# A change to a kernel

A Trainium2 kernel in Tile. Each change is traced through the code before it is run; then its result is given, and at the end why.

## The inputs

From the reference program:

~~~python
D_MODEL = 1024
BATCH = 1
SEQ = 1024
DEPTH = 1
SSM_HEADS = 16
SSM_HEAD_DIM = 64
SSM_WIDTH = SSM_HEADS * SSM_HEAD_DIM
SSM_GROUPS = 2
SSM_STATE = 128
CONV_WIDTH = 4
CHUNK = 128
CONV_DIM = SSM_WIDTH + 2 * SSM_GROUPS * SSM_STATE
ATT_HEADS = 16
ATT_HEAD_DIM = 64
ATT_WIDTH = ATT_HEADS * ATT_HEAD_DIM
Q_BLOCK = 128
MIX_WIDTH = SSM_WIDTH + ATT_WIDTH
D_FF = 4 * D_MODEL
SPLITS = [SSM_WIDTH,
          SSM_WIDTH + CONV_DIM,
          SSM_WIDTH + CONV_DIM + SSM_HEADS,
          SSM_WIDTH + CONV_DIM + SSM_HEADS + ATT_WIDTH,
          SSM_WIDTH + CONV_DIM + SSM_HEADS + 2 * ATT_WIDTH,
          SSM_WIDTH + CONV_DIM + SSM_HEADS + 3 * ATT_WIDTH]
IN_COLS = SPLITS[-1] + ATT_HEADS
DEEPNORM_ALPHA = (2.0 * DEPTH) ** 0.25
DEEPNORM_BETA = (8.0 * DEPTH) ** -0.25
LN_EPS = 1e-5
RMS_EPS = 1e-5
kernel_name = "hymba_ssd_fox_deepnorm_adaln"
_drawn_inputs = setup_inputs
def setup_inputs(seed: int = 0) -> dict:
    key = jax.random.key(seed)
    ks = jax.random.split(key, 24)
    f32 = jnp.float32
    nrm = lambda k, shape, s: jax.random.normal(k, shape, f32) * s
    dt0 = jnp.exp(jax.random.uniform(ks[6], (DEPTH, SSM_HEADS), f32,
                                     np.log(1e-3).astype(np.float32), np.log(1e-1).astype(np.float32)))
    return {
        "x": nrm(ks[0], (BATCH, SEQ, D_MODEL), 1.0),
        "c": nrm(ks[1], (BATCH, D_MODEL), 1.0),
        "w_ada": nrm(ks[2], (DEPTH, D_MODEL, 6 * D_MODEL), 0.5 * D_MODEL ** -0.5),
        "b_ada": nrm(ks[3], (DEPTH, 6 * D_MODEL), 0.01),
        "w_in": nrm(ks[4], (DEPTH, D_MODEL, IN_COLS), D_MODEL ** -0.5),
        "conv_w": nrm(ks[5], (DEPTH, CONV_WIDTH, CONV_DIM), CONV_WIDTH ** -0.5),
        "conv_b": nrm(ks[7], (DEPTH, CONV_DIM), 0.01),
        "dt_bias": dt0 + jnp.log(-jnp.expm1(-dt0)),
        "a_log": jnp.log(jax.random.uniform(ks[8], (DEPTH, SSM_HEADS), f32, 1.0, 16.0)),
        "d_skip": 1.0 + nrm(ks[9], (DEPTH, SSM_HEADS), 0.1),
        "ssm_norm_w": 1.0 + nrm(ks[10], (DEPTH, SSM_WIDTH), 0.05),
        "f_bias": jax.random.uniform(ks[11], (DEPTH, ATT_HEADS), f32, 1.0, 4.0),
        "attn_norm_w": 1.0 + nrm(ks[12], (DEPTH, ATT_WIDTH), 0.05),
        "w_out": nrm(ks[13], (DEPTH, MIX_WIDTH, D_MODEL), DEEPNORM_BETA * MIX_WIDTH ** -0.5),
        "ln1_g": 1.0 + nrm(ks[14], (DEPTH, D_MODEL), 0.05),
        "ln1_b": nrm(ks[15], (DEPTH, D_MODEL), 0.01),
        "w_ff_in": nrm(ks[16], (DEPTH, D_MODEL, D_FF), D_MODEL ** -0.5),
        "w_ff_out": nrm(ks[17], (DEPTH, D_FF, D_MODEL), DEEPNORM_BETA * D_FF ** -0.5),
        "ln2_g": 1.0 + nrm(ks[18], (DEPTH, D_MODEL), 0.05),
        "ln2_b": nrm(ks[19], (DEPTH, D_MODEL), 0.01),
    }
def setup_inputs(seed=0):
    import zlib
    import numpy as np
    out = dict(_drawn_inputs(seed))
    spreads = {}
    factors = {'b_ada': 3.593,
     'conv_b': 8.0,
     'ssm_norm_w': 3.402,
     'attn_norm_w': 3.369,
     'ln1_b': 5.587,
     'ln2_b': 5.694}
    for name, (base, spread) in spreads.items():
        noise = np.random.default_rng([zlib.crc32(name.encode()), seed]).standard_normal(out[name].shape)
        drawn = base * np.exp(spread * noise) if base else spread * noise
        out[name] = __import__('jax').numpy.asarray(drawn.astype(out[name].dtype))
    for name, factor in factors.items():
        out[name] = (out[name] * factor).astype(out[name].dtype)
    return out
~~~

## The kernel

This version passes the check below. Parts that the changes do not touch are left out, as marked.

~~~python
from contextlib import ExitStack, contextmanager
import concourse.bass as bass
import concourse.tile as tile
from concourse import mybir
from concourse.masks import make_identity
from concourse._compat import with_exitstack
F32 = mybir.dt.float32
F32R = mybir.dt.float32r
BF16 = mybir.dt.bfloat16
AF = mybir.ActivationFunctionType
ALU = mybir.AluOpType
PSUM = bass.MemoryType.PSUM
DRAM = bass.MemoryType.DRAM
P = 128
D = 1024
T = 1024
KT = D // P
TB = T // P
NH = 16
NPAIR = 8
NF = 32
ALPHA = 2.0 ** 0.25
LN_EPS = 1e-5
RMS_EPS = 1e-5
NEG = -1.0e30
TAPS = None
@with_exitstack
def layer_kernel(ctx, tc, x, xT, cols, rows3, w_ada, b_ada, w_in, w_dtf, w_out, ln_rows, w1, w2, out):
    nc = tc.nc
    def tap(name, t):
        if TAPS is not None and name in TAPS:
            shape = list(t.shape)
            o = nc.dram_tensor(f"tap_{name}", shape, F32, kind="ExternalOutput").ap()
            nc.sync.dma_start(out=o, in_=t)
    cst = ctx.enter_context(tc.tile_pool(name="cst", bufs=1))
    sb = ctx.enter_context(tc.tile_pool(name="sb", bufs=1))
    sm = ctx.enter_context(tc.tile_pool(name="sm", bufs=4))
    ps = ctx.enter_context(tc.tile_pool(name="ps", bufs=1, space=PSUM))
    dr = ctx.enter_context(tc.tile_pool(name="dr", bufs=1, space=DRAM))
    SLOTS = {"hx": 8, "qk": 8, "v": 4, "w": 3, "raw": 2, "P": 5, "pt": 4, "cum": 2, "misc": 3}
    def T4(tag, name, dt=F32, shape=(P, 1024)):
        return sb.tile(list(shape), dt, name=name, tag=tag, bufs=SLOTS[tag])
    def R4(tag, name, shape=(P, 1024)):
        return T4(tag, name, F32R, shape)
    PB = {"mm": 1, "S": 2, "t": 2, "o": 1}
    def PT(tag, name, shape=(P, 512), dt=F32):
        return ps.tile(list(shape), dt, name=name, tag=tag, bufs=PB[tag])
    def mm(o, l, r, start, stop):
        nc.tensor.matmul(o, l, r, start=start, stop=stop)
    def load(o, i):
        return nc.sync.dma_start(out=o, in_=i)
    store = load
    @contextmanager
    def after(ins):
        with tc.issue_after(ins.ins):
            yield
    def split(raw, hi, lo, hi_eng="pool", scale=None, lo_eng="dve"):
        if scale is None:
            if hi_eng == "pool":
                nc.gpsimd.tensor_scalar(hi, raw, 1.0, 1.0, op0=ALU.mult, op1=ALU.mult)
            elif hi_eng == "act":
                nc.scalar.copy(hi, raw)
            else:
                nc.vector.tensor_copy(hi, raw)
            eng = nc.vector if lo_eng == "dve" else nc.gpsimd
            eng.tensor_tensor(lo, raw, hi.bitcast(F32), op=ALU.subtract)
        else:
            nc.scalar.activation(hi, raw, AF.Copy, scale=scale)
            nc.vector.scalar_tensor_tensor(lo, raw, scale, hi.bitcast(F32), op0=ALU.mult, op1=ALU.subtract)
    identf = cst.tile([P, P], F32, name="identf")
    make_identity(nc, identf)
    identb = cst.tile([P, P], BF16, name="identb")
    nc.vector.tensor_copy(identb, identf)
    ones = cst.tile([P, P], F32, name="ones")
    nc.vector.memset(ones, 1.0)
    tri = cst.tile([P, P], F32, name="tri")
    nc.gpsimd.affine_select(tri, ones, pattern=[[1, P]], compare_op=ALU.is_ge, fill=0.0, base=0,
                            channel_multiplier=-1)
    maskf = cst.tile([P, P], F32, name="maskf")
    nc.vector.memset(maskf, 0.0)
    nc.gpsimd.affine_select(maskf, maskf, pattern=[[-1, P]], compare_op=ALU.is_ge, fill=NEG, base=0,
                            channel_multiplier=1)
    maskb = cst.tile([P, P], BF16, name="maskb")
    nc.vector.tensor_copy(maskb, maskf)
    mhalf = cst.tile([P, 8], F32, name="mhalf")
    nc.vector.memset(mhalf, -0.5)
    sgn = cst.tile([P, 32], F32, name="sgn")
    nc.vector.memset(sgn[:, :16], 1.0)
    nc.vector.memset(sgn[:, 16:], -1.0)
    col = cst.tile([P, 156], F32, name="col")
    load(col, cols)
    b_t = col[:, 8:56]
    cw = col[:, 56:104].rearrange("p (a b) -> p a b", b=4)
# ... lines 94 to 97 left out
    c_act = cst.tile([P, KT], F32, name="c_act")
    nc.scalar.activation(c_act, col[:, 0:8], AF.Silu)
    SH1, SC1, G1, SH2, SC2, G2 = range(6)
    mod_t = cst.tile([P, 6, KT], F32, name="mod_t")
    def ada_sum(sec, j, tag, name):
        raw = T4(tag, "raw_ada", shape=(P, KT, P))
        load(raw, w_ada[sec * 8 + j])
        nc.gpsimd.tensor_tensor(raw, raw, c_act.unsqueeze(2).broadcast_to([P, KT, P]), op=ALU.mult)
        red = sb.tile([P, P], F32, name="ada_red", tag="q2", bufs=4)
        nc.vector.tensor_reduce(red, raw.rearrange("p k c -> p c k"), axis=mybir.AxisListType.X, op=ALU.add)
        return red
    hT = []
    marks = {}
    ADA_TAGS = ["P"] * 5 + ["pt"] * 4 + ["cum"] * 2 + ["P"] * 5
    HI_DVE = 5
    PE_ADA = 2
    def h_tile(j):
        pst = PT("t", "ada_ps", (P, 2))
        for i, sec in enumerate((SC1, SH1)):
            if j < PE_ADA:
                raw = T4(ADA_TAGS[2 * j + i], "raw_ada", shape=(P, KT, P))
                load(raw, w_ada[sec * 8 + j])
                for k in range(KT):
                    mm(pst[:, i:i + 1], raw[:, k, :], c_act[:, k:k + 1], k == 0, k == KT - 1)
            else:
                mm(pst[:, i:i + 1], ada_sum(sec, j, ADA_TAGS[2 * j + i], "r"), ones[:, 0:1], True, True)
        nc.vector.scalar_tensor_tensor(mod_t[:, SC1, j:j + 1], pst[:, 0:1], 1.0, b_t[:, 8 + j:9 + j],
                                       op0=ALU.add, op1=ALU.add)
        nc.vector.tensor_tensor(mod_t[:, SH1, j:j + 1], pst[:, 1:2], b_t[:, j:j + 1], op=ALU.add)
        xt = T4("v", "xt")
        marks["xt"] = load(xt, xT[j * P:(j + 1) * P, :])
        nc.scalar.activation(xt, xt, AF.Identity, scale=mod_t[:, SC1, j:j + 1], bias=mod_t[:, SH1, j:j + 1])
        t = sb.tile([P, 2, T], F32R, name="h_hl", tag="hx", bufs=SLOTS["hx"])
        split(xt, t[:, 0, :], t[:, 1, :], "dve" if j >= HI_DVE else "act")
        hT.append((t[:, 0, :], t[:, 1, :]))
    g_rows = {}
    gsum = {}
    def ada_rest(sec, j):
        red = ada_sum(sec, j, "raw", "r")
        yield
        pst = PT("mm", "adar_ps", (P, P))
        if sec in (G1, G2):
            mm(pst, ones, red, True, True)
            if j == 0:
                gsum[sec] = dr.tile([P, 1024], F32, name=f"grow{sec}")
            g = sb.tile([P, P], F32, name="ada_g", tag="q2", bufs=4)
            nc.vector.tensor_copy(g, pst)
            load(gsum[sec][:, j * P:(j + 1) * P], g)
        else:
            mm(pst[:, 0:1], red, ones[:, 0:1], True, True)
# ... lines 148 to 150 left out
    def ada_some(n):
        for g in pend:
            next(g, None)
        pend.clear()
        for _ in range(min(n, len(rest))):
            g = ada_rest(*rest.pop(0))
            next(g)
            pend.append(g)
    def w_prep(src, hi_eng="pool", tag="w"):
        raw = T4("raw", "raw_w", shape=(P, KT, P))
        ld = load(raw, src)
        w = []
        for kh in range(2):
            t = R4(tag, "w_hl", (P, 2, 4, P))
            split(raw[:, kh * 4:kh * 4 + 4, :], t[:, 0], t[:, 1], hi_eng)
            w.append(t)
        return w, ld
    def wk_(w, k):
        return w[k // 4][:, 0, k % 4, :], w[k // 4][:, 1, k % 4, :]
    def proj(w, half, M=P, o=None, tag="mm", ks=range(KT)):
        if o is None:
            o = PT(tag, "mm_ps")
        ts = slice(half * 512, half * 512 + 512)
        for k in ks:
            whi, wlo = wk_(w, k)
            mm(o[:M], whi, hT[k][0][:, ts], k == 0, False)
            mm(o[:M], whi, hT[k][1][:, ts], False, False)
            mm(o[:M], wlo, hT[k][0][:, ts], False, k == KT - 1)
        return o
# ... lines 180 to 184 left out
    ZI, XI, QI, KI, VI = 0, 8, 20, 28, 36
# ... lines 186 to 188 left out
    row3 = cst.tile([P, 48], F32, name="row3")
# ... lines 190 to 193 left out
    for half in range(2):
# ... lines 195 to 199 left out
    dtn = cst.tile([P, 8, 32], F32, name="dtn")
# ... lines 201 to 217 left out
    an = cst.tile([P, 16], F32, name="an")
    nc.scalar.activation(an, alog, AF.Exp)
    al = cst.tile([P, 8, 32], F32, name="al")
# ... lines 221 to 227 left out
    cs = cst.tile([P, 8, 32], F32, name="cs")
    tot = cst.tile([P, 8, 32], F32, name="tot")
    nc.vector.tensor_copy(tot, ttp)
    nc.vector.tensor_copy(cs, csp)
    dte = cst.tile([P, 8, 16], F32, name="dte")
    nc.vector.tensor_tensor(dte, tot[:, :, :16], cs[:, :, :16], op=ALU.subtract)
    nc.scalar.activation(dte, dte, AF.Exp)
    etot = cst.tile([P, 8, 16], F32, name="etot")
    nc.scalar.activation(etot, tot[:, :, :16], AF.Exp)
    rowd = dr.tile([32, T], F32, name="rowd")
    def row_form(first):
        rows = T4("misc", "rows")
        for hb in range(2):
            rp = PT("t", "r_ps")
            for b in range(4):
                nc.tensor.transpose(rp[:16, b * P:(b + 1) * P], cs[:, hb * 4 + b, first:first + 16], identf)
            nc.vector.tensor_copy(rows[:16, hb * 512:hb * 512 + 512], rp[:16])
        load(rowd[first:first + 16, :], rows[:16])
    row_form(0)
    def forget_rows():
        off = cst.tile([P, 8, 16], F32, name="off")
        nc.vector.tensor_copy(off[:, 0, :], tot[:, 0, 16:])
        for b in range(1, 7):
            nc.vector.tensor_tensor(off[:, b, :], off[:, b - 1, :], tot[:, b, 16:], op=ALU.add)
        nc.vector.tensor_tensor(cs[:, 1:, 16:], cs[:, 1:, 16:], off[:, 0:7, :], op=ALU.add)
        row_form(16)
# ... lines 254 to 262 left out
        for half in range(2):
# ... lines 264 to 273 left out
    def z_tile(i):
        w, _ = w_prep(w_in[ZI + i])
        z = T4("qk", "z_s")
        for half in range(2):
            o = proj(w, half, tag="t")
            nc.scalar.activation(z[:, half * 512:half * 512 + 512], o, AF.Silu)
        return z
    persist = ["P", "P", "P", "P", "P", "pt"]
    CT, BN, CBM = [], [], []
    def group_prep(g):
        wb = w_first[0] if g == 0 else None
        bT = conv_tile(8 + g, "qk", "qk", wb, PT("S", "b_ps", (P, 1024)) if g == 0 else None)
        cT = conv_tile(10 + g, "qk", persist[3 * g], None, PT("S", "c_ps", (P, 1024)) if g == 0 else None)
        bn = T4(persist[3 * g + 1], "b_nat", shape=(P, 8, P))
# ... lines 288 to 299 left out
    yd = dr.tile([16, P, T], F32, name="yd")
# ... lines 301 to 346 left out
    FR_AT = 0
# ... lines 348 to 350 left out
    xz = [(conv_tile(0, "qk", "qk", w_x), z_tile(0))]
    for p in range(NPAIR - 1):
        wn = w_prep(w_in[XI + p + 1])[0]
        ssd(p, *xz[p])
        xz.append((conv_tile(p + 1, "qk", "qk", wn), z_tile(p + 1)))
# ... lines 356 to 360 left out
    def qkv(p, st):
        ws = [w_prep(w_in[QI + p])]
        yield
        for n, idx, scale in (("q", KI + p, 0.125), ("k", VI + p, 1.0), ("v", None, None)):
# ... lines 365 to 372 left out
            for half in range(2):
# ... lines 374 to 378 left out
                if idx is not None:
                    e = sm.tile([P, 512], F32, name="qk_e", tag="o_half", bufs=2)
# ... lines 381 to 390 left out
        for half in range(2):
# ... lines 392 to 400 left out
    def probs(st, h, g, cum):
# ... lines 402 to 404 left out
        for i in range(2):
            tb = 2 * g + i
            W = (tb + 1) * P
# ... lines 408 to 423 left out
            m = sm.tile([P, 4], F32, name="m", tag="m", bufs=6)
# ... lines 425 to 432 left out
    def swap(st, h, g):
        q1 = st["q"][h]
        t0 = 2 * g * P
        q2 = sb.tile([P, 256], F32R, name="q2", tag="q2", bufs=4)
        store(q2[0:64, :].bitcast(F32), q1[64:128, t0:t0 + 256].bitcast(F32))
        store(q2[64:128, :].bitcast(F32), q1[0:64, t0:t0 + 256].bitcast(F32))
        st.setdefault("q2", {})[h, g] = q2
    def weigh(st, h, g, pts, og):
        for cc in range(g + 1):
            last = cc == g
# ... lines 443 to 459 left out
    def finish(p, g, o, yT):
        gs = slice(g * 256, g * 256 + 256)
        for h in range(2):
            mine = slice(h * 64, h * 64 + 64)
            other = slice(64 - h * 64, 128 - h * 64)
            ot = sm.tile([P, 256], F32, name="o_half", tag="o_2", bufs=2)
            nc.scalar.copy(ot[mine, :], o[other, h, :])
            nc.vector.tensor_tensor(yT[mine, gs], o[mine, h, :], ot[mine, :], op=ALU.add)
        if g == 3:
# ... lines 469 to 471 left out
            if p == NPAIR - 1:
                marks["last"] = ld
    def mod_row(sec, tag, name):
        g = T4(tag, name)
        bb = T4("v", "b_row")
        load(g, gsum[sec])
        load(bb, b_ada[sec * 1024:(sec + 1) * 1024].unsqueeze(0).broadcast_to([P, 1024]))
        nc.vector.scalar_tensor_tensor(g, g, 1.0, bb, op0=ALU.add, op1=ALU.add)
        return g
    def row(i, tag, name):
        r = T4(tag, name) if tag != "hx" else sb.tile([P, 1024], F32, name=name, tag="hx", bufs=SLOTS["hx"])
        load(r, ln_rows[i:i + 1, :].broadcast_to([P, 1024]))
        return r
    def wout_prep(k, tag):
        raw = T4("raw", "raw_o")
        load(raw, w_out[k * P:(k + 1) * P, :])
        if tag == "hx":
            t = sb.tile([P, 2, 1024], F32R, name="wo_hl", tag="hx", bufs=SLOTS["hx"])
# ... lines 490 to 499 left out
    def y_block(part, tb, rtag):
        raw = T4(rtag, "y_raw", shape=(P, KT, P))
# ... lines 502 to 509 left out
        red = sb.tile([P, P], F32, name="sq_red", tag="q2", bufs=4)
        nc.vector.tensor_reduce(red, raw.rearrange("p k t -> p t k"), axis=mybir.AxisListType.X, op=ALU.add)
        return [parts, red]
    def y_rms(y):
        o = PT("S" if "last" in marks else "t", "rms_ps", (P, 2))
        mm(o[:, 0:1], y[1], ones[:, 0:1], True, True)
        r = sm.tile([P, 2], F32, name="r_rms", tag="r_rms", bufs=4)
        nc.vector.tensor_scalar(r[:, 0:1], o[:, 0:1], 1.0 / 1024.0, RMS_EPS, op0=ALU.mult, op1=ALU.add)
        nc.gpsimd.tensor_tensor(r[:, 1:2], r[:, 0:1], mhalf[:, 0:1], op=ALU.pow)
        y[1] = r[:, 1:2]
    def out_mm(o, y, wo, half, ks):
        ds = slice(half * 512, half * 512 + 512)
        for k in ks:
            yhi, ylo = y[0][k // 4][:, 0, k % 4, :], y[0][k // 4][:, 1, k % 4, :]
            mm(o, yhi, wo[k][0][:, ds], k == 0, False)
            mm(o, yhi, wo[k][1][:, ds], False, False)
            mm(o, ylo, wo[k][0][:, ds], False, k == KT - 1)
    u0d = dr.tile([TB, P, D], F32, name="u0d")
    def out_ssm(part1):
# ... lines 529 to 533 left out
        for tb in range(TB):
            u = T4("misc", "u0")
            nxt = None
            for half in range(2):
# ... lines 538 to 549 left out
                yield
            store(u0d[tb], u)
            y = nxt
            tags = ["qk"] * 4 + ["pt"] * 2 + ["v", "w"]
            if tb == 1:
                with after(marks["y", 0, 2]):
                    part1["wo"] = [wout_prep(8 + k, tags[k]) for k in range(2)]
            if "last" in marks:
                with after(marks["y", 0, min(tb + 1, TB - 1)]):
                    k = len(part1["wo"])
                    part1["wo"] += [wout_prep(8 + i, tags[i]) for i in range(k, min(k + WO_STEP, KT))]
            if tb == Y1_AT:
                part1["y"] = y_block(1, 0, "cum")
    PIECES = {p: (0, 3, 1, 3) for p in range(NPAIR)}
    PIECES[6] = (2, 2, 3, 1)
    PIECES[7] = (0, 1, 2, 3)
    WO_STEP = 3
    Y1_AT = 5
    SSD_AT = 3
    QK_DONE = 13
    Q_DONE = 9
    part1 = {}
    sts = [dict() for _ in range(NPAIR)]
    for i, _ in enumerate(qkv(0, sts[0])):
        if i == SSD_AT:
            ssd(NPAIR - 1, *xz[NPAIR - 1])
# ... lines 576 to 579 left out
    def start(unit):
        p, g, h = unit
        if g == 0 and h == 0:
            for hh in range(2):
                cum = T4("cum", "cumrow")
                marks["cum"] = load(cum, rowd[16 + 2 * p + hh:17 + 2 * p + hh, :].broadcast_to([P, T]))
                cums[hh] = cum
            ys[p] = T4("misc", "y_attT")
        return probs(sts[p], h, g, cums[h])
    done = {}
    def fills():
        for p in range(1, NPAIR):
            done[p] = 0
            for _ in qkv(p, sts[p]):
                done[p] += 1
                yield
            done[p] = 99
        yield from out_ssm(part1)
    fill = fills()
    def fill_to(p, count):
        while done.get(p, 0) < count:
            next(fill)
    swap(sts[0], 0, 0)
    swap(sts[0], 1, 0)
    pts = start(units[0])
    ops = None
    for n, (p, g, h) in enumerate(units):
        if g == 3 and h == 1 and p + 1 < NPAIR:
            fill_to(p + 1, QK_DONE if p + 1 < NPAIR - 1 else 99)
        if n + 2 < len(units):
            p2, g2, h2_ = units[n + 2]
            if g2 == 0 and h2_ == 0:
                fill_to(p2, Q_DONE)
            swap(sts[p2], h2_, g2)
        nxt = start(units[n + 1]) if n + 1 < len(units) else None
        for _ in range(PIECES[p][g]):
            next(fill, None)
        if g == 0 and h == 0 and p:
            fill_to(p, 99)
        if h == 0:
            ops = PT("o", "o_ps", (P, 2, 256))
        weigh(sts[p], h, g, pts, ops[:, h, :])
        if h == 1:
            finish(p, g, ops, ys[p])
            if g in (1, 3) or p == 7:
                ada_some(2)
        pts = nxt
    g2t = cst.tile([P, 8], F32, name="g2t")
    b2t = cst.tile([P, 8], F32, name="b2t")
# ... lines 629 to 631 left out
    def norm(u, o=None, act=False):
        st = sm.tile([P, 2, 6], F32, name="bn", tag="bn", bufs=2)
        mv = sm.tile([P, 4], F32, name="mv", tag="mv", bufs=2)
        for i in range(2):
            ds = slice(i * 512, i * 512 + 512)
            if o is not None:
                nc.vector.tensor_tensor(u[:, ds], u[:, ds], o[i], op=ALU.add)
            nc.vector.bn_stats(st[:, i, :], u[:, ds])
        nc.vector.bn_aggr(mv[:, 0:2], st)
        nc.vector.tensor_scalar(mv[:, 2:3], mv[:, 1:2], LN_EPS, None, op0=ALU.add)
        nc.gpsimd.tensor_tensor(mv[:, 3:4], mv[:, 2:3], mhalf[:, 0:1], op=ALU.pow)
        if act is None:
            return mv
        if act:
            nc.vector.scalar_tensor_tensor(mv[:, 2:3], mv[:, 0:1], -1.0, mv[:, 3:4], op0=ALU.mult, op1=ALU.mult)
            nc.scalar.activation(u, u, AF.Identity, bias=mv[:, 2:3], scale=mv[:, 3:4])
        else:
            nc.vector.tensor_scalar(u, u, mv[:, 0:1], mv[:, 3:4], op0=ALU.subtract, op1=ALU.mult)
    for _ in fill:
        pass
    wo = part1["wo"]
    g1row = mod_row(G1, "v", "g1row")
    x2d = dr.tile([TB, P, D], F32, name="x2d")
    h2 = [[[sb.tile([P, 4, 512], F32R, name="h2_hl", tag="hx", bufs=SLOTS["hx"]) for _ in range(2)]
           for _ in range(2)] for _ in range(2)]
    def to_h2(tb, u):
        ts = slice(tb % 4 * P, (tb % 4 + 1) * P)
        for hb in range(2):
            tp = PT("S", "t_ps")
            ht = sm.tile([P, 4, P], F32, name="h2_t", tag="o_half", bufs=2)
            for b in range(4):
                k = hb * 4 + b
                nc.tensor.transpose(tp[:, b * P:(b + 1) * P], u[:, k * P:(k + 1) * P], identf)
            for b in range(4):
                k = hb * 4 + b
                nc.scalar.activation(ht[:, b, :], tp[:, b * P:(b + 1) * P], AF.Identity, bias=b2t[:, k:k + 1],
                                     scale=g2t[:, k:k + 1])
            hi, lo = h2[tb // 4][hb]
            split(ht, hi[:, :, ts], lo[:, :, ts], "act")
        store(x2d[tb], u)
    y = part1["y"]
    y_rms(y)
    before = None
    for tb in range(TB):
        ynext = y_block(1, tb + 1, "cum") if tb + 1 < TB else None
        u = T4("misc", "u1")
        load(u, u0d[tb])
        xt = T4("raw", "x_t")
        load(xt, x[tb * P:(tb + 1) * P, :])
        for half in range(2):
            ds = slice(half * 512, half * 512 + 512)
            o = PT(("mm", "o", "t", "t")[(2 * tb + half) % 4], "mm_ps")
            out_mm(o, y, wo, half, range(KT))
            if half == 1 and ynext is not None:
                y_rms(ynext)
            nc.vector.scalar_tensor_tensor(u[:, ds], o, y[1], u[:, ds], op0=ALU.mult, op1=ALU.add)
            nc.gpsimd.tensor_tensor(u[:, ds], u[:, ds], g1row[:, ds], op=ALU.mult)
            nc.vector.scalar_tensor_tensor(u[:, ds], xt[:, ds], ALPHA, u[:, ds], op0=ALU.mult, op1=ALU.add)
        norm(u)
        if before is not None:
            to_h2(*before)
        before = (tb, u)
        y = ynext
    to_h2(*before)
    acctags = ["pt"] * 4 + ["P"] * 3 + ["cum"]
    acc = [None] * TB
    with after(marks["y", 1, 7]):
        g2row = mod_row(G2, "cum", "g2row")
    def ff1(f):
        with after(marks["y", 1, 7]):
            w, _ = w_prep(w1[f], tag=("w", "P")[f % 2])
        ahi = R4("qk", "a_hi")
        alo = R4("qk", "a_lo")
        for half in range(2):
            hs = slice(half * 512, half * 512 + 512)
            o = PT(("mm", "t", "o", "t")[(2 * f + half) % 4], "mm_ps")
            for k in range(KT):
                xhi, xlo = (t[:, k % 4, :] for t in h2[half][k // 4])
                whi, wlo = wk_(w, k)
                mm(o, whi, xhi, k == 0, False)
                mm(o, whi, xlo, False, False)
                mm(o, wlo, xhi, False, k == KT - 1)
            r = sm.tile([P, 512], F32, name="ffr", tag="o_half", bufs=2)
            nc.scalar.activation(r, o, AF.Relu)
            nc.gpsimd.tensor_tensor(r, r, r, op=ALU.mult)
            nc.scalar.copy(ahi[:, hs], r)
            nc.vector.tensor_tensor(alo[:, hs], r, ahi[:, hs].bitcast(F32), op=ALU.subtract)
        return ahi, alo
    def w2_prep(f, tag):
        raw = T4("raw", "raw_w2")
        with after(marks["y", 1, 7]):
            load(raw, w2[f * P:(f + 1) * P, :])
        nc.gpsimd.tensor_tensor(raw, raw, g2row, op=ALU.mult)
        hi = R4(tag, "w2_hi")
        lo = R4(tag, "w2_lo")
        split(raw, hi, lo, "act")
        return hi, lo
    groups = [2] * 14 + [4]
    f = 0
    for gi, gf in enumerate(groups):
        final = gi == len(groups) - 1
        a = []
        w = []
        for i in range(gf):
            a.append(ff1(f))
            w.append(w2_prep(f, "v" if i < 2 else "misc" if i == 2 else "w"))
            f += 1
        if final:
            with after(marks["y", 1, 7]):
                ln2g = row(2, "hx", "ln2g")
                ln2b = row(3, "hx", "ln2b")
        for tb in range(TB):
            ts = slice(tb * P, (tb + 1) * P)
            last = final and tb == TB - 1
            if last:
                oh = [PT("S", "s_ps"), PT("S", "s_ps")]
            else:
                o = PT("S", "s_ps", (P, 1024))
                oh = [o[:, :512], o[:, 512:]]
            for half in range(2):
                ds = slice(half * 512, half * 512 + 512)
                for i in range(gf):
                    mm(oh[half], a[i][0][:, ts], w[i][0][:, ds], i == 0, False)
                    mm(oh[half], a[i][0][:, ts], w[i][1][:, ds], False, False)
                    mm(oh[half], a[i][1][:, ts], w[i][0][:, ds], False, i == gf - 1)
            u = acc[tb]
            if gi == 1 and tb == 0:
                with after(marks["y", 1, 7]):
                    ln1g = row(0, "misc", "ln1g")
                    ln1b = row(1, "misc", "ln1b")
                nc.gpsimd.tensor_scalar(ln1g, ln1g, ALPHA, 1.0, op0=ALU.mult, op1=ALU.mult)
                nc.gpsimd.tensor_scalar(ln1b, ln1b, ALPHA, 1.0, op0=ALU.mult, op1=ALU.mult)
            if gi == tb + 1:
                x2 = T4("misc", "x2")
                load(x2, x2d[tb])
                nc.gpsimd.tensor_tensor(x2, x2, ln1g, op=ALU.mult)
                nc.gpsimd.tensor_tensor(x2, x2, ln1b, op=ALU.add)
                nc.gpsimd.tensor_tensor(u, u, x2, op=ALU.add)
            if gi == 0:
                u = acc[tb] = T4(acctags[tb], "ffacc")
                nc.scalar.copy(u, o)
            elif not final:
                nc.vector.tensor_tensor(u, u, o, op=ALU.add)
            else:
                if last:
                    mv = norm(u, oh, act=None)
                    for hf in range(2):
                        ds = slice(hf * 512, hf * 512 + 512)
                        nc.vector.scalar_tensor_tensor(u[:, ds], u[:, ds], mv[:, 0:1], ln2g[:, ds], op0=ALU.subtract,
                                                       op1=ALU.mult)
                        nc.vector.scalar_tensor_tensor(u[:, ds], u[:, ds], mv[:, 3:4], ln2b[:, ds], op0=ALU.mult,
                                                       op1=ALU.add)
                        store(out[ts, ds], u[:, ds])
                    continue
                norm(u, oh, act=True)
                for hf, eng in enumerate((nc.gpsimd, nc.vector)):
                    ds = slice(hf * 512, hf * 512 + 512)
                    eng.tensor_tensor(u[:, ds], u[:, ds], ln2g[:, ds], op=ALU.mult)
                    eng.tensor_tensor(u[:, ds], u[:, ds], ln2b[:, ds], op=ALU.add)
                    store(out[ts, ds], u[:, ds])
_OUTS = [((1024, 1024), "float32")]
def prepare(inputs):
    import numpy as np
    n = {k: np.asarray(v) for k, v in inputs.items()}
    cc = np.ascontiguousarray
    def cols(w, first, count):
        return w[:, first:first + count * 128].reshape(8, 128, count, 128).transpose(2, 1, 0, 3)
    x = n["x"][0]
    w_in = n["w_in"][0]
    zc, xb, dtc, qc = 0, 1024, 2560, 2576
    fc = qc + 3 * 1024
    order = np.concatenate([cols(w_in, zc, 8), cols(w_in, xb, 12), cols(w_in, qc, 24)], axis=0)
    w_dtf = np.concatenate([w_in[:, dtc:dtc + 16], w_in[:, fc:fc + 16]], axis=1)
    t8 = lambda v: v.reshape(-1, 128).T
    return {
        "x": cc(x),
        "xT": cc(x.T),
        "cols": cc(np.concatenate([
            t8(n["c"][0]), t8(n["b_ada"][0]), n["conv_w"][0].reshape(4, 12, 128).transpose(2, 1, 0).reshape(128, 48),
            t8(n["conv_b"][0]), t8(np.repeat(n["d_skip"][0], 64)), t8(n["ssm_norm_w"][0]), t8(n["attn_norm_w"][0]),
            t8(n["ln1_g"][0]), t8(n["ln1_b"][0])], axis=1)),
        "rows3": cc(np.concatenate([n["dt_bias"][0], n["f_bias"][0], n["a_log"][0]])),
        "w_ada": cc(cols(n["w_ada"][0], 0, 48)),
        "b_ada": cc(n["b_ada"][0]),
        "w_in": cc(order),
        "w_dtf": cc(w_dtf.reshape(8, 128, 32).transpose(1, 0, 2)),
        "w_out": cc(n["w_out"][0]),
        "ln_rows": cc(np.stack([n["ln1_g"][0], n["ln1_b"][0], n["ln2_g"][0], n["ln2_b"][0]])),
        "w1": cc(cols(n["w_ff_in"][0], 0, 32)),
        "w2": cc(n["w_ff_out"][0]),
    }
def kernel(**inputs):
    import concourse.bacc as bacc
    from concourse.bass_utils import run_bass_kernel_spmd
    nc = bacc.Bacc("TRN2", target_bir_lowering=False, num_devices=1)
    laid = prepare(inputs)
    arrays, args = {}, []
    for name, a in laid.items():
        arrays[f"in_{name}_dram"] = a
        args.append(nc.dram_tensor(f"in_{name}_dram", a.shape, mybir.dt.from_np(a.dtype), kind="ExternalInput").ap())
    for i, (shape, dtype) in enumerate(_OUTS):
        args.append(nc.dram_tensor(f"out_{i}_dram", shape, F32, kind="ExternalOutput").ap())
    with tile.TileContext(nc, schedule_with_timeline_sim=True) as tc:
        layer_kernel(tc, *args)
    r = run_bass_kernel_spmd(nc, [arrays], core_ids=[0])
    return r.results[0]["out_0_dram"].reshape(1, 1024, 1024)
~~~

## The check

Each version is built for the chip and then run in the instruction-level simulator with its race detector on. The run must end, and the outputs must be finite and agree with the reference within bounds. A version can fail by a data race, a semaphore race, a deadlock, NaN or inf, wrong values, a read of memory that it has not written, or a refusal by the build. The simulator fills memory that was never written with NaN and refuses most reads of bytes that still belong to an earlier tile. Tile gives a tile its slot at its first write; tiles of one tag take their slots in the order in which the code first writes them, while other ready work may be reordered; a deadlock over slots is found when the kernel is built.

## Change 1, to the kernel above

~~~diff
--- before.py
+++ after.py
@@ -37,7 +37,7 @@
     sm = ctx.enter_context(tc.tile_pool(name="sm", bufs=4))
     ps = ctx.enter_context(tc.tile_pool(name="ps", bufs=1, space=PSUM))
     dr = ctx.enter_context(tc.tile_pool(name="dr", bufs=1, space=DRAM))
-    SLOTS = {"hx": 8, "qk": 8, "v": 4, "w": 3, "raw": 2, "P": 5, "pt": 4, "cum": 2, "misc": 3}
+    SLOTS = {"hx": 8, "qk": 8, "v": 4, "w": 3, "raw": 2, "P": 5, "pt": 4, "cum": 2, "misc": 3, "ex": 3}
     def T4(tag, name, dt=F32, shape=(P, 1024)):
         return sb.tile(list(shape), dt, name=name, tag=tag, bufs=SLOTS[tag])
     def R4(tag, name, shape=(P, 1024)):
@@ -652,22 +652,48 @@
     wo = part1["wo"]
     g1row = mod_row(G1, "v", "g1row")
     x2d = dr.tile([TB, P, D], F32, name="x2d")
-    h2 = [[[sb.tile([P, 4, 512], F32R, name="h2_hl", tag="hx", bufs=SLOTS["hx"]) for _ in range(2)]
-           for _ in range(2)] for _ in range(2)]
+    def add(eng, o, a, b):
+        eng.tensor_tensor(o, a, b, op=ALU.add)
+    def sub(eng, o, a, b):
+        eng.tensor_tensor(o, a, b, op=ALU.subtract)
+    def HX(name, dt=F32, shape=(P, 4, 512)):
+        return sb.tile(list(shape), dt, name=name, tag="hx", bufs=SLOTS["hx"])
+    hb_hl = {o: [HX("h2_hl", F32R, (P, 2, 2, 512)) for _ in range(2)] for o in (1, 2, 3)}
+    hf = [HX("h2_f") for _ in range(2)]
+    t2f = [T4("ex", "h2_t2", shape=(P, 2, 512)) for _ in range(2)]
+    t3f = [T4(tag, "h2_t3", shape=(P, 2, 512)) for tag in ("ex", "P")]
     def to_h2(tb, u):
-        ts = slice(tb % 4 * P, (tb % 4 + 1) * P)
+        js = slice(tb % 4 * P, (tb % 4 + 1) * P)
+        eng = nc.vector if tb == TB - 1 else nc.gpsimd
+        hts = []
         for hb in range(2):
             tp = PT("S", "t_ps")
-            ht = sm.tile([P, 4, P], F32, name="h2_t", tag="o_half", bufs=2)
             for b in range(4):
                 k = hb * 4 + b
                 nc.tensor.transpose(tp[:, b * P:(b + 1) * P], u[:, k * P:(k + 1) * P], identf)
+            if tb < 4:
+                ht = hf[hb][:, :, js]
+            else:
+                ht = sm.tile([P, 4, P], F32, name="h2_t", tag="o_half", bufs=2)
             for b in range(4):
                 k = hb * 4 + b
                 nc.scalar.activation(ht[:, b, :], tp[:, b * P:(b + 1) * P], AF.Identity, bias=b2t[:, k:k + 1],
                                      scale=g2t[:, k:k + 1])
-            hi, lo = h2[tb // 4][hb]
-            split(ht, hi[:, :, ts], lo[:, :, ts], "act")
+            hts.append(ht)
+            o = (1, 2)[hb] if tb < 4 else (None, 3)[hb]
+            if o:
+                for i in range(2):
+                    t = hb_hl[o][i]
+                    split(ht[:, 2 * i:2 * i + 2, :], t[:, :, 0, js], t[:, :, 1, js], "act")
+        if tb >= 4:
+            b12, b22 = hts
+            for i in range(2):
+                ks = slice(2 * i, 2 * i + 2)
+                t1, t4 = hf[0][:, ks, js], hf[1][:, ks, js]
+                sub(eng, t1, b12[:, ks, :], t1)
+                sub(eng, t3f[i][:, :, js], b22[:, ks, :], b12[:, ks, :])
+                sub(eng, t2f[i][:, :, js], b22[:, ks, :], t1)
+                sub(eng, t4, t4, t2f[i][:, :, js])
         store(x2d[tb], u)
     y = part1["y"]
     y_rms(y)
@@ -693,102 +719,284 @@
         before = (tb, u)
         y = ynext
     to_h2(*before)
-    acctags = ["pt"] * 4 + ["P"] * 3 + ["cum"]
-    acc = [None] * TB
-    with after(marks["y", 1, 7]):
-        g2row = mod_row(G2, "cum", "g2row")
-    def ff1(f):
-        with after(marks["y", 1, 7]):
-            w, _ = w_prep(w1[f], tag=("w", "P")[f % 2])
-        ahi = R4("qk", "a_hi")
-        alo = R4("qk", "a_lo")
-        for half in range(2):
-            hs = slice(half * 512, half * 512 + 512)
-            o = PT(("mm", "t", "o", "t")[(2 * f + half) % 4], "mm_ps")
-            for k in range(KT):
-                xhi, xlo = (t[:, k % 4, :] for t in h2[half][k // 4])
-                whi, wlo = wk_(w, k)
-                mm(o, whi, xhi, k == 0, False)
-                mm(o, whi, xlo, False, False)
-                mm(o, wlo, xhi, False, k == KT - 1)
-            r = sm.tile([P, 512], F32, name="ffr", tag="o_half", bufs=2)
-            nc.scalar.activation(r, o, AF.Relu)
-            nc.gpsimd.tensor_tensor(r, r, r, op=ALU.mult)
-            nc.scalar.copy(ahi[:, hs], r)
-            nc.vector.tensor_tensor(alo[:, hs], r, ahi[:, hs].bitcast(F32), op=ALU.subtract)
-        return ahi, alo
-    def w2_prep(f, tag):
-        raw = T4("raw", "raw_w2")
-        with after(marks["y", 1, 7]):
-            load(raw, w2[f * P:(f + 1) * P, :])
-        nc.gpsimd.tensor_tensor(raw, raw, g2row, op=ALU.mult)
-        hi = R4(tag, "w2_hi")
-        lo = R4(tag, "w2_lo")
-        split(raw, hi, lo, "act")
-        return hi, lo
-    groups = [2] * 14 + [4]
-    f = 0
-    for gi, gf in enumerate(groups):
-        final = gi == len(groups) - 1
-        a = []
-        w = []
-        for i in range(gf):
-            a.append(ff1(f))
-            w.append(w2_prep(f, "v" if i < 2 else "misc" if i == 2 else "w"))
-            f += 1
-        if final:
+    NP = NF // 2
+    NS = NP - 2
+    DOUBLES = (2, 2, 2, 1)
+    adr = [dr.tile([7, P, 2, 512], F32, name=f"ad{i}") for i in range(NS // 2)]
+    adl = dr.tile([4, P, 1024], F32, name="adl")
+    def hop(o, k):
+        t = hb_hl[o]
+        if len(t) == 2:
+            return t[k // 2][:, k % 2, 0, :], t[k // 2][:, k % 2, 1, :]
+        return t[k][:, 0, :], t[k][:, 1, :]
+    def h_split(o, src, tags):
+        hb_hl[o] = []
+        for k in range(4):
+            t = R4(tags[k], "h2_s", (P, 2, 512))
+            split(src(k), t[:, 0, :], t[:, 1, :], "act")
+            hb_hl[o].append(t)
+    optags = ["P", "P", "v", "P", "w", "P", "v", "P"]
+    opn = [0]
+    def w1_ops(n):
+        tag = ("raw", "cum")[n % 2]
+        r = []
+        for i in range(2):
+            t = T4(tag, "raw_w", shape=(P, KT, P))
             with after(marks["y", 1, 7]):
-                ln2g = row(2, "hx", "ln2g")
-                ln2b = row(3, "hx", "ln2b")
-        for tb in range(TB):
-            ts = slice(tb * P, (tb + 1) * P)
-            last = final and tb == TB - 1
+                load(t, w1[2 * n + i])
+            r.append(t)
+        a11, a12, a21, a22 = r[0][:, 0:4, :], r[0][:, 4:8, :], r[1][:, 0:4, :], r[1][:, 4:8, :]
+        def op(src):
+            t = R4(optags[opn[0] % len(optags)], "w_op", (P, 2, 4, P))
+            opn[0] += 1
+            split(src, t[:, 0], t[:, 1], "act")
+            return t
+        yield 1, op(a11)
+        yield 2, op(a12)
+        s3 = sm.tile([P, 4, P], F32, name="w_s3", tag="o_half", bufs=2)
+        sub(nc.gpsimd, s3, a11, a21)
+        add(nc.gpsimd, a21, a21, a22)
+        sub(nc.gpsimd, a11, a21, a11)
+        sub(nc.gpsimd, a12, a12, a11)
+        yield 5, op(a21)
+        yield 6, op(a11)
+        yield 4, op(a22)
+        yield 7, op(s3)
+        yield 3, op(a12)
+    class Pair:
+        def __init__(self, n):
+            self.n = n
+            self.w = w1_ops(n)
+            if n % 2:
+                xy, zv = PT("S", "f_ps", (P, 1024)), PT("S", "f_ps", (P, 1024))
+                self.bank = {"X": xy[:, :512], "Y": xy[:, 512:], "Z": zv[:, :512], "V": zv[:, 512:]}
+            else:
+                self.bank = {b: PT(t, "f_ps") for b, t in zip("XYZV", ("mm", "o", "t", "t"))}
+            self.e = [T4("ex", "f_e", shape=(P, 2, 512)) for _ in range(2)]
+            self.c = HX("a_c")
+            self.s = None
+        def product(self, bank, first, last):
+            o = self.bank[bank]
+            i, w = next(self.w)
+            for k in range(4):
+                bhi, blo = hop(i, k)
+                whi, wlo = w[:, 0, k, :], w[:, 1, k, :]
+                for m, (l, r) in enumerate(((whi, bhi), (whi, blo), (wlo, bhi))):
+                    nc.tensor.matmul(o, l, r, start=first and k == 0 and m == 0, stop=last and k == 3 and m == 2,
+                                     skip_group_check=True)
+        def run(self, steps):
+            bank, (e0, e1), c = self.bank, self.e, self.c
+            p1, p5, u2, u3 = e0[:, 0, :], e0[:, 1, :], e1[:, 0, :], e1[:, 1, :]
+            def square(i):
+                nc.vector.scalar_tensor_tensor(c[:, i, :], c[:, i, :], 0.0, c[:, i, :], op0=ALU.max, op1=ALU.mult)
+            for st in steps:
+                if st == 1:
+                    self.product("X", True, False)
+                    nc.scalar.copy(p1, bank["X"])
+                elif st == 2:
+                    self.product("Y", True, True)
+                    add(nc.vector, c[:, 0, :], bank["Y"], p1)
+                    square(0)
+                elif st == 5:
+                    self.product("Z", True, False)
+                    nc.scalar.copy(p5, bank["Z"])
+                elif st == 6:
+                    self.product("X", False, False)
+                    nc.scalar.copy(u2, bank["X"])
+                elif st == 4:
+                    self.product("V", True, True)
+                elif st == 7:
+                    self.product("X", False, True)
+                    nc.scalar.copy(u3, bank["X"])
+                    add(nc.vector, c[:, 1, :], bank["V"], u3)
+                    square(1)
+                    add(nc.vector, c[:, 2, :], p5, u3)
+                    square(2)
+                elif st == 3:
+                    self.product("Z", False, True)
+                    add(nc.vector, c[:, 3, :], bank["Z"], u2)
+                    square(3)
+                    self.out()
+        def out(self):
+            n, c = self.n, self.c
+            if n >= NS:
+                f = 2 * (n - NS)
+                for i, (ff, th) in enumerate(((0, 0), (1, 0), (1, 1), (0, 1))):
+                    store(adl[f + ff, :, th * 512:th * 512 + 512], c[:, i, :])
+                return
+            ad, at = adr[n // 2], n % 2
+            store(ad[0:3, :, at, :].rearrange("o p c -> p o c"), c[:, 0:3, :])
+            s, t = (T4("misc", "a_s", shape=(P, 2, 512)) for _ in range(2))
+            a11, a12, a22, a21 = (c[:, i, :] for i in range(4))
+            add(nc.gpsimd, s[:, 0, :], a21, a22)
+            sub(nc.gpsimd, s[:, 1, :], s[:, 0, :], a11)
+            store(ad[3:5, :, at, :].rearrange("o p c -> p o c"), s)
+            sub(nc.gpsimd, t[:, 0, :], a11, a21)
+            sub(nc.gpsimd, t[:, 1, :], a12, s[:, 1, :])
+            store(ad[5:7, :, at, :].rearrange("o p c -> p o c"), t)
+    ORDER = (1, 2, 5, 6, 4, 7, 3)
+    first = [Pair(0), Pair(1)]
+    for p in first:
+        p.run(ORDER[:2])
+    h_split(5, lambda k: hf[0][:, k, :], ["qk"] * 4)
+    h_split(6, lambda k: t2f[k // 2][:, k % 2, :], ["qk"] * 4)
+    h_split(4, lambda k: hf[1][:, k, :], ["v", "v", "w", "w"])
+    h_split(7, lambda k: t3f[k // 2][:, k % 2, :], ["pt"] * 4)
+    for p in first:
+        p.run(ORDER[2:])
+    for n in range(2, NP):
+        Pair(n).run(ORDER)
+    AD = {1: 0, 2: 1, 4: 2, 5: 3, 6: 4, 7: 5, 3: 6}
+    wtags = ["raw", "raw", "cum", "cum", "ex", "ex", "ex", "w", "w", "w"]
+    wn = [0]
+    w2r = w2.rearrange("(n i p) d -> p i n d", i=2, p=P)
+    def w2_double(d):
+        r = {}
+        for key, i, h in ((11, 0, 0), (22, 1, 1), (21, 1, 0), (12, 0, 1)):
+            t = T4(wtags[wn[0] % len(wtags)], "raw_w2", shape=(P, 2, 512))
+            wn[0] += 1
+            with after(marks["y", 1, 7]):
+                load(t, w2r[:, i, 2 * d:2 * d + 2, h * 512:h * 512 + 512])
+            r[key] = t
+        return r
+    def pieces(r):
+        yield 1, r[11]
+        yield 3, r[22]
+        yield 2, r[21]
+        sub(nc.gpsimd, r[11], r[12], r[11])
+        sub(nc.gpsimd, r[12], r[22], r[12])
+        sub(nc.gpsimd, r[22], r[22], r[11])
+        yield 6, r[22]
+        yield 7, r[12]
+        yield 5, r[11]
+        sub(nc.gpsimd, r[21], r[21], r[22])
+        yield 4, r[21]
+    Q = {}
+    atags = ["pt", "P"]
+    d0 = 0
+    for gi, gd in enumerate(DOUBLES):
+        last = gi == len(DOUBLES) - 1
+        ds_ = range(d0, d0 + gd)
+        d0 += gd
+        its = [pieces(w2_double(d)) for d in ds_]
+        for step in range(7):
+            ops = []
+            for d, it in zip(ds_, its):
+                i, src = next(it)
+                bhl = [R4("qk", "w2_op", (P, 2, 512)) for _ in range(2)]
+                split(src, bhl[0], bhl[1], "act")
+                al_ = T4("v", "a_ld", shape=(P, 2, 512))
+                load(al_, adr[d][AD[i]])
+                ahl = [R4(t, "a_op", (P, 2, 512)) for t in atags]
+                split(al_, ahl[0], ahl[1], "act")
+                ops.append((ahl, bhl))
+            if gi == 0:
+                Q[i] = HX("q_acc")
+            for jj in range(2):
+                o = PT("S", "s_ps", (P, 1024))
+                for h in range(2):
+                    js = slice((2 * jj + h) * P, (2 * jj + h + 1) * P)
+                    oh = o[:, h * 512:h * 512 + 512]
+                    todo = [(l, r) for ahl, bhl in ops for n in range(2)
+                            for l, r in ((ahl[0][:, n, js], bhl[0][:, n, :]), (ahl[0][:, n, js], bhl[1][:, n, :]),
+                                         (ahl[1][:, n, js], bhl[0][:, n, :]))]
+                    for m, (l, r) in enumerate(todo):
+                        mm(oh, l, r, m == 0, m == len(todo) - 1)
+                q = Q[i][:, 2 * jj:2 * jj + 2, :].rearrange("p j c -> p (j c)")
+                if gi == 0:
+                    nc.scalar.copy(q, o)
+                else:
+                    add(nc.vector, q, q, o)
             if last:
-                oh = [PT("S", "s_ps"), PT("S", "s_ps")]
-            else:
-                o = PT("S", "s_ps", (P, 1024))
-                oh = [o[:, :512], o[:, 512:]]
-            for half in range(2):
-                ds = slice(half * 512, half * 512 + 512)
-                for i in range(gf):
-                    mm(oh[half], a[i][0][:, ts], w[i][0][:, ds], i == 0, False)
-                    mm(oh[half], a[i][0][:, ts], w[i][1][:, ds], False, False)
-                    mm(oh[half], a[i][1][:, ts], w[i][0][:, ds], False, i == gf - 1)
-            u = acc[tb]
-            if gi == 1 and tb == 0:
-                with after(marks["y", 1, 7]):
-                    ln1g = row(0, "misc", "ln1g")
-                    ln1b = row(1, "misc", "ln1b")
-                nc.gpsimd.tensor_scalar(ln1g, ln1g, ALPHA, 1.0, op0=ALU.mult, op1=ALU.mult)
-                nc.gpsimd.tensor_scalar(ln1b, ln1b, ALPHA, 1.0, op0=ALU.mult, op1=ALU.mult)
-            if gi == tb + 1:
+                if i == 2:
+                    add(nc.vector, Q[2], Q[2], Q[1])
+                elif i == 6:
+                    add(nc.vector, Q[6], Q[6], Q[1])
+                elif i == 7:
+                    add(nc.vector, Q[7], Q[7], Q[6])
+                elif i == 5:
+                    add(nc.vector, Q[3], Q[3], Q[6])
+                    add(nc.vector, Q[3], Q[3], Q[5])
+                    add(nc.vector, Q[5], Q[5], Q[7])
+                elif i == 4:
+                    add(nc.vector, Q[4], Q[4], Q[7])
+        if gi == 0:
+            with after(marks["y", 1, 7]):
+                ln1g = row(0, "misc", "ln1g")
+                ln1b = row(1, "misc", "ln1b")
+            nc.gpsimd.tensor_scalar(ln1g, ln1g, ALPHA, 1.0, op0=ALU.mult, op1=ALU.mult)
+            nc.gpsimd.tensor_scalar(ln1b, ln1b, ALPHA, 1.0, op0=ALU.mult, op1=ALU.mult)
+            resd = dr.tile([TB, P, D], F32, name="resd")
+            for tb in range(TB):
                 x2 = T4("misc", "x2")
                 load(x2, x2d[tb])
                 nc.gpsimd.tensor_tensor(x2, x2, ln1g, op=ALU.mult)
                 nc.gpsimd.tensor_tensor(x2, x2, ln1b, op=ALU.add)
-                nc.gpsimd.tensor_tensor(u, u, x2, op=ALU.add)
-            if gi == 0:
-                u = acc[tb] = T4(acctags[tb], "ffacc")
-                nc.scalar.copy(u, o)
-            elif not final:
-                nc.vector.tensor_tensor(u, u, o, op=ALU.add)
+                store(resd[tb], x2)
+        if gi == 2:
+            with after(marks["y", 1, 7]):
+                g2row = mod_row(G2, "misc", "g2row")
+                ln2g = row(2, "misc", "ln2g")
+                ln2b = row(3, "misc", "ln2b")
+    fa, fw = [], []
+    for i in range(4):
+        al_ = T4("v", "a_ld")
+        load(al_, adl[i])
+        ahl = [R4(t, "a_op") for t in atags]
+        split(al_, ahl[0], ahl[1], "act")
+        fa.append(ahl)
+        f = 2 * NS + i
+        rw = T4(wtags[i], "raw_w2")
+        with after(marks["y", 1, 7]):
+            load(rw, w2[f * P:(f + 1) * P, :])
+        nc.gpsimd.tensor_tensor(rw, rw, g2row, op=ALU.mult)
+        whl = [R4("qk", "w2_op") for _ in range(2)]
+        split(rw, whl[0], whl[1], "act")
+        fw.append(whl)
+    def norm2(us, oh):
+        st = sm.tile([P, 2, 6], F32, name="bn", tag="bn", bufs=2)
+        mv = sm.tile([P, 4], F32, name="mv", tag="mv", bufs=2)
+        for i in range(2):
+            add(nc.vector, us[i], us[i], oh[i])
+            nc.vector.bn_stats(st[:, i, :], us[i])
+        nc.vector.bn_aggr(mv[:, 0:2], st)
+        nc.vector.tensor_scalar(mv[:, 2:3], mv[:, 1:2], LN_EPS, None, op0=ALU.add)
+        nc.gpsimd.tensor_tensor(mv[:, 3:4], mv[:, 2:3], mhalf[:, 0:1], op=ALU.pow)
+        return mv
+    for tb in range(TB):
+        us = [Q[i][:, tb % 4, :] for i in ((2, 3) if tb < 4 else (4, 5))]
+        rs = T4(("w", "ex")[tb % 2], "res")
+        with after(marks["y", 1, 7]):
+            load(rs, resd[tb])
+        for h, u in enumerate(us):
+            ds = slice(h * 512, h * 512 + 512)
+            nc.gpsimd.tensor_tensor(u, u, g2row[:, ds], op=ALU.mult)
+            add(nc.gpsimd, u, u, rs[:, ds])
+    for tb in range(TB):
+        ts = slice(tb * P, (tb + 1) * P)
+        us = [Q[i][:, tb % 4, :] for i in ((2, 3) if tb < 4 else (4, 5))]
+        last = tb == TB - 1
+        oh = [PT("S", "s_ps"), PT("S", "s_ps")]
+        for half in range(2):
+            ds = slice(half * 512, half * 512 + 512)
+            for i in range(4):
+                mm(oh[half], fa[i][0][:, ts], fw[i][0][:, ds], i == 0, False)
+                mm(oh[half], fa[i][0][:, ts], fw[i][1][:, ds], False, False)
+                mm(oh[half], fa[i][1][:, ts], fw[i][0][:, ds], False, i == 3)
+        mv = norm2(us, oh)
+        if not last:
+            nc.vector.scalar_tensor_tensor(mv[:, 2:3], mv[:, 0:1], -1.0, mv[:, 3:4], op0=ALU.mult, op1=ALU.mult)
+        for h, u in enumerate(us):
+            ds = slice(h * 512, h * 512 + 512)
+            if last:
+                nc.vector.scalar_tensor_tensor(u, u, mv[:, 0:1], ln2g[:, ds], op0=ALU.subtract, op1=ALU.mult)
+                nc.vector.scalar_tensor_tensor(u, u, mv[:, 3:4], ln2b[:, ds], op0=ALU.mult, op1=ALU.add)
             else:
-                if last:
-                    mv = norm(u, oh, act=None)
-                    for hf in range(2):
-                        ds = slice(hf * 512, hf * 512 + 512)
-                        nc.vector.scalar_tensor_tensor(u[:, ds], u[:, ds], mv[:, 0:1], ln2g[:, ds], op0=ALU.subtract,
-                                                       op1=ALU.mult)
-                        nc.vector.scalar_tensor_tensor(u[:, ds], u[:, ds], mv[:, 3:4], ln2b[:, ds], op0=ALU.mult,
-                                                       op1=ALU.add)
-                        store(out[ts, ds], u[:, ds])
-                    continue
-                norm(u, oh, act=True)
-                for hf, eng in enumerate((nc.gpsimd, nc.vector)):
-                    ds = slice(hf * 512, hf * 512 + 512)
-                    eng.tensor_tensor(u[:, ds], u[:, ds], ln2g[:, ds], op=ALU.mult)
-                    eng.tensor_tensor(u[:, ds], u[:, ds], ln2b[:, ds], op=ALU.add)
-                    store(out[ts, ds], u[:, ds])
+                eng = (nc.gpsimd, nc.vector)[h]
+                nc.scalar.activation(u, u, AF.Identity, bias=mv[:, 2:3], scale=mv[:, 3:4])
+                eng.tensor_tensor(u, u, ln2g[:, ds], op=ALU.mult)
+                eng.tensor_tensor(u, u, ln2b[:, ds], op=ALU.add)
+            store(out[ts, ds], u)
 _OUTS = [((1024, 1024), "float32")]
 def prepare(inputs):
     import numpy as np
@@ -823,7 +1031,7 @@
 def kernel(**inputs):
     import concourse.bacc as bacc
     from concourse.bass_utils import run_bass_kernel_spmd
-    nc = bacc.Bacc("TRN2", target_bir_lowering=False, num_devices=1)
+    nc = bacc.Bacc("TRN2", target_bir_lowering=False, num_devices=1, dynamic_dma_scratch_size=1024)
     laid = prepare(inputs)
     arrays, args = {}, []
     for name, a in laid.items():
~~~

### Trace

1. Hunks in order.
- `SLOTS` gains `"ex": 3`: three 4096-byte slots.
- `h2` goes. In come six split tiles in `hb_hl`, two `hf` (all tag `hx`), `t2f` in `ex`, and `t3f` in `ex` and `P`. `to_h2` is rewritten.
- The feed-forward becomes a seven-product scheme. `Pair` (tags `raw`, `cum`, `ex`, `hx`, `misc`, `o_half`, and `P`, `v`, `w` for its operands; all eight PSUM banks) stores to DRAM `adr` and `adl`.
- The second matmul runs over `DOUBLES` with `Q` in `hx`, then a tail over four plain blocks with `norm2`.
- `Bacc` gets `dynamic_dma_scratch_size=1024`.

2. Space. The printed pools before the change: `hx` 65536, `qk` 32768, `v` 16384, `w` 12288, `raw` 8192, `P` 20480, `pt` 16384, `cum` 8192, `misc` 12288, `q2` 4096, `o_half` 4096, `o_2` 2048. That is 202752, plus about 9520 of constants and about 512 of small tiles: 212784. With a 16384 scratch it makes 229168 of 229376, and the base builds. `ex` adds 12288 and the scratch gives back 15360, so the total falls by 3072 bytes. No other tag grows: `HX` is 4·512·4 = 8192, the old `hx` size; `w_op` and `h2_s` are 4096. It fits.

3. Is a 1024-byte scratch too small? The Trainium skill's SBUF page ties that carveout to SWDGE rings. `load` and `store` are `nc.sync.dma_start`, and no printed line issues a DMA from gpsimd. Partly left-out lines cannot be judged.

4. Who writes the h operands? For tb=0, `ht = hf[hb][:, :, 0:128]` is written by the activation, then split into `hb_hl[1]` (hb=0, B11) and `hb_hl[2]` (hb=1, B21). For tb=4, js is again 0:128. `ht` is `o_half`, two live of two. hb=0 gives `None`, hb=1 splits into `hb_hl[3]` (B22). Then `t1 = b12 - hf[0]` = T1, `t3f` = B22−B12, `t2f` = B22−T1, `t4` = B21−T2. tb=7 covers 384:512 on VectorE. Every column of all tiles is written before `h_split`.

5. Do the seven products add up? Weights: `s3` = A11−A21, `a21` = S1, `a11` = S1−A11 = S2, `a12` = A12−S2 = S4. X holds P1, then P1+P6 (`u2`), then +P7 (`u3`). c0 = P2+P1. c1 = V+u3, where P4 uses B21−T2, hence the plus. c2 = p5+u3. c3 = Z (P5+P3)+u2. These are C11, C21, C22 and C12. `square` computes max(c,0)·c, the squared ReLU. In-place weight updates follow the `op` that reads them, and Tile tracks that order.

6. PSUM. Pair 0 takes `mm`, `o`, `t`, `t`; pair 1 takes two 1024-wide `S` tiles, X and Y in separate banks. `start` is set only at k=0, m=0 of the first product in each bank, so no start clears another open sum: one group per bank. Is copying X in mid-group legal? The Trainium skill's PSUM page allows a synchronised read of a partial sum, and the next matmul into X follows the ACT read as a write after read. Step 6 passes start False, finds the bits set and adds, as intended.

7. Deadlock over `hx`? Eight slots are held by six `hb_hl` and two `hf`. Pair 0's `c` is first written in step 2, before `h_split(5)` in code. Does `h_split(5)` need anything from `c`? It reads `hf[0]` and writes `qk`, whose old `wo` users end with the output loop. It is ready, so it may go ahead; `hf[0]` is released and `c` of pair 0 gets it. `c` of pair 1 gets `hf[1]` after `h_split(4)` into `v`,`v`,`w`,`w`. Ahead of those in `v` stands only pair 1's first operand (optags[2]), with four slots. No cycle.

8. Deadlock over `ex`? First-write order is `t2f` ×2 and `t3f[0]`, then e0 of pair 0, e0 of pair 1, e1 of pair 0, e1 of pair 1. e0 waits for `t2f`, freed by `h_split(6)` into the other four `qk` slots. e1 of pair 0 waits for `t3f[0]`, freed by `h_split(7)` into `pt`. Neither split depends on an `e`. e1 of pair 1 waits for pair 0's end, which comes first in code. `P` holds `t3f[1]` and three operands, four of five. Clean.

9. Middle pair 2: `raw` waits for pair 0's weights, `c` for pair 0's stores. The operand tags leave `v` 2, `w` 1 and `P` 5 slots, and operands die after twelve matmuls. `s3` takes one `o_half`. `out` uses two of three `misc`. Pair 15: `f` = 2, and the stores fill `adl[2]` and `adl[3]`, both halves; pair 14 fills 0 and 1.

10. DRAM order of pieces. `ad[0:3]` = A11, A12, A22 from c0..c2: c1 is block 1, first tokens, hence A12 as tokens×features. `ad[3]` = S1, `[4]` = S2, `[5]` = S3, `[6]` = S4. `AD` maps 5→3, 6→4, 7→5, 3→6. At d=0, `at` 0 and 1 come from pairs 0 and 1; d=6 from pairs 12 and 13. All seven planes are written before the loads.

11. Second product. `w2r[:, i, 2*d:2*d+2, ...]` gives row blocks 2n+i, shape [128,2,512], matching. Yield order 1,3,2,6,7,5,4: T1 in r11, T3 in r12, T2 in r22, and B21−T2 for 4. In the last group Q2 = P1+P2, Q6 = P1+P6, Q7 = Q6+P7, Q3 = P3+Q6+P5, then Q5 += Q7, Q4 += Q7. Q5 is read before its own update. Four quadrants are correct.

12. Slots there. `Q` takes seven of eight `hx` after the pairs. A step of two doubles takes four of eight `qk`, two `pt`, two `P`. `wtags` group 0 takes raw, raw, cum, cum, ex, ex, ex, w; group 1 w, w, raw, raw, cum, cum, ex, ex. `misc` holds `ln1g`, `ln1b` and one `x2`, later exactly `g2row`, `ln2g`, `ln2b`.

13. Tail. `fa` holds four `pt` and four `P`; `fw` all eight `qk`; `rw` two `raw` and two `cum`. Rows 2·14+i = 28..31 match `adl`. `fw` already carries g2; `Q` is multiplied by `g2row` and receives `resd`, then `norm2` adds `oh`. Nothing is scaled twice. Both `S` tiles are 512 wide in 1024 slots. tb=7 maps to Q4, Q5 row 3.

14. Engine legality. GpSimd operands are all SBUF; each VectorE add has one PSUM input; `scalar_tensor_tensor` on `c` is in SBUF. Numerically, every operand is still split hi/lo and sums stay fp32, so the added cancellation stays near fp32 rounding.

15. Weighing. No fault follows from the printed lines. The riskiest access is pair 0's first write to `c` and `e`, in slots still held by `hf` and `t2f`; `h_split(5)` and `h_split(6)`, which need only free `qk` slots, close it. Remaining doubt lies in the mid-group PSUM reads and in the reduced scratch. The forecast is a pass.

Verdict before the run: it passes the check (chance of passing: 82 in 100).

### Result

The version passed the check. It also gave the right result on a Trainium2 chip.

## Why change 1 passed

A near version deadlocked:

~~~text
DeadlockException: Deadlock detected!
Tile a_s_10135 (needed by I-10136, InstTensorTensor from kernel.py::656) is waiting for a slot of tag 'hx' of pool 'sb' (bufs=8); all of that tag's slots are held by a_c_9917, a_c_9922, h2_hl_8990, h2_hl_8991, h2_hl_8992, h2_hl_8993, h2_hl_8994, h2_hl_8995.
Tile raw_w_10938 (needed by I-10939, InstDMACopy from kernel.py::51) is waiting for a slot of tag 'cum' of pool 'sb' (bufs=2); all of that tag's slots are held by raw_w_10660, raw_w_10662.
Tile w_op_10749 (needed by I-10750, InstTensorCopy from kernel.py::62) is waiting for a slot of tag 'w' of pool 'sb' (bufs=3); all of that tag's slots are held by h2_s_10027, h2_s_10030, w_op_10542.
[cut]
~~~

From that version to this one:

~~~diff
--- before.py
+++ after.py
@@ -736,5 +736,5 @@
             split(src(k), t[:, 0, :], t[:, 1, :], "act")
             hb_hl[o].append(t)
-    optags = ["P", "misc", "P", "v", "P", "misc", "P", "w", "P", "misc", "v"]
+    optags = ["P", "P", "v", "P", "w", "P", "v", "P"]
     opn = [0]
     def w1_ops(n):
@@ -827,11 +827,12 @@
             ad, at = adr[n // 2], n % 2
             store(ad[0:3, :, at, :].rearrange("o p c -> p o c"), c[:, 0:3, :])
-            s = HX("a_s")
+            s, t = (T4("misc", "a_s", shape=(P, 2, 512)) for _ in range(2))
             a11, a12, a22, a21 = (c[:, i, :] for i in range(4))
             add(nc.gpsimd, s[:, 0, :], a21, a22)
             sub(nc.gpsimd, s[:, 1, :], s[:, 0, :], a11)
-            sub(nc.gpsimd, s[:, 2, :], a11, a21)
-            sub(nc.gpsimd, s[:, 3, :], a12, s[:, 1, :])
-            store(ad[3:7, :, at, :].rearrange("o p c -> p o c"), s)
+            store(ad[3:5, :, at, :].rearrange("o p c -> p o c"), s)
+            sub(nc.gpsimd, t[:, 0, :], a11, a21)
+            sub(nc.gpsimd, t[:, 1, :], a12, s[:, 1, :])
+            store(ad[5:7, :, at, :].rearrange("o p c -> p o c"), t)
     ORDER = (1, 2, 5, 6, 4, 7, 3)
     first = [Pair(0), Pair(1)]
~~~

Pool `sb` has eight `hx` slots. Six hold `hb_hl[1]`, `hb_hl[2]` and `hb_hl[3]`, two tiles each. Products 1, 2 and 3 of every `Pair` read them, so none is freed before the last pair. The last two slots pass from `hf` to `self.c = HX("a_c")` of pairs 0 and 1, so `hx` is full when pair 0 comes to `out()`.

`out()` of each of the first 14 pairs needs scratch while its own `c` is still being read. The line that keeps this right is `s, t = (T4("misc", "a_s", shape=(P, 2, 512)) for _ in range(2))`: two 4096-byte tiles in a three-slot tag.

The near version wrote `s = HX("a_s")`. Its message shows `a_s_10135` waiting for `hx`, held by `a_c_9917`, `a_c_9922` and six `h2_hl`. The `c` of that pair cannot be freed before the GpSimd operations that write `s` from it. The other `c` likely belongs to the next pair, whose `out()` needs an `a_s` as well. The waits on `cum` and `w` are likely consequences.

The new `optags` takes operands out of `misc`, leaving its three slots to `s` and `t`. Whether the old `optags` would also have built with the moved scratch was not run. The rule comes from the code and the message: a tile waits until a slot of its tag is released.

The trace in hindsight. The forecast was right. Steps 7 and 9 decide it: step 7 counts `hx` full, and step 9 puts the scratch elsewhere ("`out` uses two of three `misc`"). Neither says that the six `hb_hl` tiles stay held through the last pair, which is the tightest point; step 15 ranks pair 0's first write to `c` and `e` instead.

Step 14 is false in "each VectorE add has one PSUM input": at most one. `add(nc.vector, c[:, 2, :], p5, u3)` and the final `Q` additions have none. Step 8 errs in two details that do not change its result. `to_h2` writes `t3f[0]` before either `t2f` tile. `e1` of pair 1 need not wait for pair 0's end, because `e0` of pair 0 is last read at product 7, in the addition of `p5` and `u3`, before product 3.

Step 3 rests partly on left-out lines. The result settles for this kernel the doubts about the 1024-byte scratch and the reads of X and Z inside an open group, in the simulator and, by the correct chip result, on the chip.

To carry over. When scratch is taken from a tag, count the tiles of that tag that later loop trips still read plus the tile the scratch is computed from. If these fill the tag, put the scratch in another tag with free slots, or raise the tag's `bufs` if SBUF allows.
